# A change to a kernel

A Trainium2 kernel in raw Bass for eight cores. Each change is traced through the code before it is run; then its result is given, and at the end why.

## The inputs

From the reference program:

~~~python
D_MODEL = 1024
BATCH = 16
SEQ = 2048
DEPTH = 1
N_MEM = 256
D_CONV = D_MODEL
CONV_WIDTH = 3
FOX_HEAD_DIM = 128
FOX_HEADS = D_MODEL // FOX_HEAD_DIM
FOX_WIDTH = FOX_HEADS * FOX_HEAD_DIM
XA_HEADS = 4
XA_HEAD_DIM = D_MODEL // XA_HEADS
XA_WIDTH = XA_HEADS * XA_HEAD_DIM
D_FF = -(-8 * D_MODEL // (3 * 256)) * 256
Q_BLOCK = 128
EPS = 1e-6
IN_SPLITS = (D_CONV, D_CONV, D_CONV, FOX_WIDTH, FOX_WIDTH, FOX_WIDTH, XA_WIDTH,
             D_MODEL, D_MODEL, D_MODEL, FOX_HEADS)
IN_COLS = sum(IN_SPLITS)
def setup_inputs(seed: int = 0) -> dict:
    key = jax.random.key(seed)
    ks = jax.random.split(key, 24)
    f32 = jnp.float32
    nrm = lambda k, shape, fan: jax.random.normal(k, shape, f32) * fan ** -0.5
    gain = lambda k, shape: 1.0 + 0.02 * jax.random.normal(k, shape, f32)
    L = DEPTH
    return {
        "x": jax.random.normal(ks[0], (BATCH, SEQ, D_MODEL), f32),
        "mem": jax.random.normal(ks[1], (BATCH, N_MEM, D_MODEL), f32),
        "norm1_g": gain(ks[2], (L, D_MODEL)),
        "w_in": nrm(ks[3], (L, D_MODEL, IN_COLS), D_MODEL),
        "conv_w": nrm(ks[4], (L, CONV_WIDTH, D_CONV), CONV_WIDTH),
        "conv_b": 0.02 * jax.random.normal(ks[5], (L, D_CONV), f32),
        "fox_f_bias": 2.0 + 2.0 * jax.random.uniform(ks[6], (L, FOX_HEADS), f32),
        "fox_q_g": gain(ks[7], (L, FOX_HEAD_DIM)),
        "fox_k_g": gain(ks[8], (L, FOX_HEAD_DIM)),
        "mem_norm_g": gain(ks[9], (L, D_MODEL)),
        "w_mem_kv": nrm(ks[10], (L, D_MODEL, 2 * XA_WIDTH), D_MODEL),
        "xa_q_g": gain(ks[11], (L, XA_HEAD_DIM)),
        "xa_k_g": gain(ks[12], (L, XA_HEAD_DIM)),
        "w_br_conv": nrm(ks[13], (L, D_CONV, D_MODEL), D_CONV),
        "w_br_fox": nrm(ks[14], (L, FOX_WIDTH, D_MODEL), FOX_WIDTH),
        "w_br_xa": nrm(ks[15], (L, XA_WIDTH, D_MODEL), XA_WIDTH),
        "w_o": nrm(ks[16], (L, D_MODEL, D_MODEL), D_MODEL),
        "norm2_g": gain(ks[17], (L, D_MODEL)),
        "w_ffn_in": nrm(ks[18], (L, D_MODEL, 2 * D_FF), D_MODEL),
        "w_ffn_out": nrm(ks[19], (L, D_FF, D_MODEL), D_FF),
    }
~~~

## The kernel

This version passes the check below. Parts that the changes do not touch are left out, as marked.

~~~python
import math
from contextlib import ExitStack
import numpy as np
import concourse.bass as bass
import concourse.mybir as mybir
from concourse.bass_utils import run_bass_kernel_spmd
F32 = mybir.dt.float32
BF16 = mybir.dt.bfloat16
AF = mybir.ActivationFunctionType
ALU = mybir.AluOpType
N_CORES = 8
D = 1024
S = 2048
NB = 2
NT = S // 128
KC = D // 128
NMEM = 256
DFF = 2816
NF = DFF // 128
IN_COLS = 10248
OFF_CB, OFF_CC, OFF_CV, OFF_FQ, OFF_FK, OFF_FV, OFF_XQ, OFF_GA, OFF_GB, OFF_GC, OFF_FF = (
    0, 1024, 2048, 3072, 4096, 5120, 6144, 7168, 8192, 9216, 10240)
EPS = 1e-6
NEG = -30000.0
V_STEP = 130
V_END = 8 * NT * V_STEP
BOUNDARY_SHARE = 3.0
SCALE_FOX = 1.0 / math.sqrt(128.0)
SCALE_XA = 1.0 / 16.0
GATE_OFF = {"fox": OFF_GB, "conv": OFF_GA, "xa": OFF_GC}
FOX_BLOCKS = [(qb, j) for qb in range(4) for j in range(4 * qb + 4)]
class Engine:
    def __init__(self, e):
        self.e = e
        self.passed = {}
    def wait_ge(self, sem, value):
        if self.passed.get(id(sem), 0) < value:
            self.passed[id(sem)] = value
            self.e.wait_ge(sem, value)
def weave(main, side, every):
    out = []
    side = list(side)
    n = 0
    for chunk in main:
        out.append(chunk)
        n += 1
        if side and n % every == 0:
            out.append(side.pop(0))
    return out + side
def norm_front(i):
    return [("nsq", i), ("nln", i), ("nrs", i), ("xn", i)]
def turned_by_dma(i):
    which, b, t = i
    return which == "1" and b > 0 or which == "2" and t >= 8
def norm_back(i):
    return [("dtr", i)] if turned_by_dma(i) else [("tr", i), ("tre", i)]
def order_norm1(b):
    out = []
    for t in range(NT):
        loads_ = range(3) if t == 0 else range(t + 2, min(t + 3, NT))
        out.append([("xload", ("1", b, n)) for n in loads_] + norm_front(("1", b, t))
                   + (norm_back(("1", b, t - 1)) if t else []))
    out.append(norm_back(("1", b, NT - 1)))
    return out
def order_v(b):
    out = []
    for t in range(NT):
        out.append(([("vones", b)] if t == 0 else []) + [("mm", ("v", b, t, 0)), ("vev0", (b, t)), ("mm", ("v", b, t, 1)), ("vev1", (b, t)),
                    ("wf", (b, t))])
    return out
def order_first_head(b):
    units = [(which, T) for T in range(4) for which in (0, 1)]
    decay = {1: [("lfadd", b), ("lfexp", b), ("lfln", b)], 3: [("dz", b), ("dzev", b)],
             4: [("dc", b), ("dcev", b)], 5: [("de", b), ("deev", b), ("bias", b)]}
    out = []
    for u in range(len(units) + 1):
        chunk = []
        if u < len(units):
            k = ("kq", b, 0) + units[u]
            chunk += [("mm", k), ("sq", k)] + ([("kqn", k)] if units[u][0] == 0 else [])
        if u > 0:
            k = ("kq", b, 0) + units[u - 1]
            chunk += [("ss", k), ("rln", k), ("rs", k)] + ([("kqn", k)] if units[u - 1][0] == 1 else [])
        out.append(chunk + decay.get(u, []))
    return out
def fox_filler(b, h):
    out = []
    due = {}
    def add(key, behind):
        out.append([("part", key)])
        out.append([("mm", key)])
        for late, what in behind:
            due.setdefault(len(out) - 1 + late, []).extend(what)
    def unit(which, T):
        k = ("kq", b, h + 1, which, T)
        if which == 0:
            add(k, [(0, [("sq", k), ("kqn", k)]), (2, [("ss", k), ("rln", k), ("rs", k)])])
        else:
            add(k, [(0, [("sq", k)]), (2, [("ss", k), ("rln", k)]), (3, [("rs", k), ("kqn", k)])])
    for T in range(4):
        k = (b, h, T)
        if h < 7:
            unit(0, T)
        add(("cc",) + k, [(0, [("ccev", k)])])
        taps = [("tap2", k)], [("tap1", k)], [("tap0", k)]
        if h < 7:
            behind = [(1, taps[0]), (2, taps[1]), (3, taps[2])]
        else:
            behind = [(1, taps[0] + taps[1]), (2, taps[2])]
        add(("cv",) + k, [(0, [("uhead", k), ("umul", k)])] + behind)
        if h < 7:
            unit(1, T)
        add(("cb",) + k, [(0, [("yconv", k)])])
    for n in sorted(due):
        if n < len(out):
            out[n] = [s for s in due[n] if s[0] == "ss"] + out[n] + [s for s in due[n] if s[0] != "ss"]
        else:
            out.append(due[n])
    return out
def order_fox(b):
    seq = [(h, i) for h in range(8) for i in range(len(FOX_BLOCKS))]
    out = [[("qk", (b, 0, 0)), ("exp", (b, 0, 0)), ("qk", (b, 0, 1)), ("exp", (b, 0, 1))]]
    late = []
    for h in range(8):
        filler = fox_filler(b, h)
        share = [BOUNDARY_SHARE if j == 4 * qb + 3 else 1.0 for qb, j in FOX_BLOCKS]
        total, so_far, given = sum(share), 0.0, 0
        for i, (qb, j) in enumerate(FOX_BLOCKS):
            chunk = [("pv", (b, h, i))] + (late.pop(0) if late else [])
            if j == 4 * qb + 3:
                k = (b, h, qb)
                chunk += [("orec", k), ("onorm", k + (0,)), ("onorm", k + (1,))]
                late = [[("ytr", k), ("yfox", k)]]
            n = h * len(FOX_BLOCKS) + i + 2
            if n < len(seq):
                chunk += [("qk", (b,) + seq[n]), ("exp", (b,) + seq[n])]
            so_far += share[i]
            upto = round(len(filler) * so_far / total)
            for piece in filler[given:upto]:
                chunk += piece
            given = upto
            out.append(chunk)
    return out + late
def order_merge(b, name):
    out = []
    for f in range(KC):
        for T in range(4):
            k = (name, b, f, T)
            chunk = [("mm", ("gate",) + k), ("gsig", k), ("mm", ("proj",) + k), ("gmul", k)]
            if name != "fox":
                chunk.append(("madd", k))
            out.append(chunk)
    return out
def order_mem(b):
    i = [("m", b, t) for t in range(2)]
    out = [norm_front(i[0]), norm_front(i[1]), norm_back(i[0]), norm_back(i[1])]
    for hx in range(4):
        k = [("mk", b, hx, c) for c in range(2)]
        out.append([("mm", k[0]), ("sq", k[0]), ("mm", k[1]), ("sq", k[1])])
        out.append([("ss", ("mk", b, hx)), ("rln", ("mk", b, hx)), ("rs", ("mk", b, hx)),
                    ("kqn", k[0]), ("kqn", k[1])])
    for half in range(2):
        for mt in range(2):
            out.append([("mm", ("mv", b, half, mt)), ("mvev", (b, half, mt))])
    return out
def xq_products(b, hx, T):
    return [step for c in range(2) for step in (("mm", ("xq", b, hx, c, T)), ("sq", ("xq", b, hx, c, T)))]
def xq_norm(b, hx, T):
    k = ("xq", b, hx, T)
    return [("ss", k), ("rln", k), ("rs", k)] + [("kqn", ("xq", b, hx, c, T)) for c in range(2)]
def order_xa(b):
    seq = [(hx, T) for hx in range(4) for T in range(4)]
    out = []
    for n in range(1, len(seq) + 2):
        chunk = []
        if n < len(seq):
            chunk += xq_products(b, *seq[n])
        if 0 <= n - 1 < len(seq):
            for mc in range(2):
                k = (b,) + seq[n - 1] + (mc,)
                chunk += [("xqk", k), ("xexp", k)]
        if n >= 2:
            k = (b,) + seq[n - 2]
            chunk += [("xl", k), ("xlln", k), ("xlrec", k)]
            for c in range(2):
                chunk += [("xpv", k + (c,)), ("yxa", k + (c,))]
        if n < len(seq):
            chunk += xq_norm(b, *seq[n])
        out.append(chunk)
    return out
def order_wo(b):
    def mms(t):
        return [("mm", ("wo", b, t, 0)), ("mm", ("wo", b, t, 1))]
    def sums(t):
        i = ("2", b, t)
        return [("woadd", (b, t, 0)), ("woadd", (b, t, 1)), ("x1st", (b, t)), ("nsq", i), ("nln", i), ("nrs", i)]
    out = [mms(0) + mms(1) + sums(0)]
    for t in range(NT):
        chunk = []
        if t + 2 < NT:
            chunk += mms(t + 2)
        if t + 1 < NT:
            chunk += sums(t + 1)
        chunk.append(("xn", ("2", b, t)))
        if t + 5 < NT:
            chunk.append(("xload", ("2", b, t + 5)))
        if t:
            chunk += norm_back(("2", b, t - 1))
        out.append(chunk)
    out.append(norm_back(("2", b, NT - 1)))
    return out
def order_ffn_in(b, hb):
    out = []
    for f in range(NF):
        for T2 in range(2):
            k = (b, hb, f, T2)
            out.append([("mm", ("fg",) + k), ("silu", k), ("mm", ("fu",) + k), ("fmul", k)])
    return out
def order_ffn_out(b, hb):
    tiles = [(half, tl) for half in range(2) for tl in range(8)]
    out = [[("yload", (b, hb) + tiles[n]) for n in range(3)]]
    for n, tile in enumerate(tiles):
        k = (b, hb) + tile
        out.append(([("yload", (b, hb) + tiles[n + 3])] if n + 3 < len(tiles) else [])
                   + [("mm", ("fo",) + k), ("foadd", k), ("ost", k)])
    return out
def order_all():
    chunks = []
    for b in range(NB):
        if b == 0:
            n1 = order_norm1(0)
            v = order_v(0)
            chunks += n1[:3] + v[:1] + [[("cols", 0), ("colsev", 0)]] + weave(n1[3:], v[1:], 1)
        else:
            chunks += order_v(b)
        chunks += order_first_head(b) + order_fox(b)
        merge = order_merge(b, "fox")
        chunks += merge[:28] + [[("xload", ("m", b, 0)), ("xload", ("m", b, 1))]] + merge[28:]
        merge = order_merge(b, "conv")
        chunks += weave(merge[:28], order_mem(b), 1) + weave(merge[28:], [xq_products(b, 0, 0), xq_norm(b, 0, 0)], 1)
        xa, merge = order_xa(b), order_merge(b, "xa")
        chunks += xa[:-2] + merge[:1] + xa[-2:-1] + merge[1:2] + xa[-1:]
        chunks += [[("xload", ("2", b, t)) for t in range(5)]] + merge[2:]
        wo = order_wo(b)
        chunks += wo[:10] + weave(order_ffn_in(b, 0), wo[10:], 5)
        rest = order_ffn_out(b, 0) + order_ffn_in(b, 1) + order_ffn_out(b, 1)
        chunks += weave(rest, order_norm1(b + 1), 4) if b + 1 < NB else rest
    return [step for chunk in chunks for step in chunk]
def build_program():
    nc = bass.Bass("TRN2", target_bir_lowering=False)
    def din(name, shape):
        return nc.dram_tensor(name, shape, F32, kind="ExternalInput").ap()
    x_d = din("x", [NB * S, D])
    mem_d = din("mem", [NB * NMEM, D])
# ... lines 255 to 275 left out
    out_d = nc.dram_tensor("out", [NB * S, D], F32, kind="ExternalOutput").ap()
# ... lines 277 to 282 left out
    def stationary_chunks(kind, b, rest, p, src, c0):
        return {(kind, b) + rest + (p,): (8, src[:, c0 + p * 256:c0 + (p + 1) * 256])}
# ... lines 285 to 306 left out
    def chunks_of(k):
# ... lines 308 to 313 left out
        if what == "kq":
            _, b, h, which, T = k
            return [("kq"[which], b, h // 2)]
        if what in ("xq", "mk"):
            return [k[:3]]
# ... lines 319 to 330 left out
    def cast_key(c):
        if c[0] in ("fg", "fu"):
            return (c[0], c[3])
        return (c[0],) + c[3:] if c[0] == "fo" else None
    loads = sorted(opens, key=lambda c: (opens[c], chunks_of(steps[opens[c]][1]).index(c)))
    casts = []
    for c in loads:
        if cast_key(c) and cast_key(c) not in casts:
            casts.append(cast_key(c))
    cast_of = {cast_key(c): c for c in reversed(loads) if cast_key(c)}
    scratch = {key: nc.dram_tensor("w_" + "_".join(str(x) for x in key), [128, 2048], BF16, kind="Internal").ap()
               for key in casts}
    W_PLACES = [("B", i) for i in range(6)], [("U", i) for i in range(4)], [("Z", i) for i in range(5)]
    w_place, w_value, w_free = {}, {}, {}
    w_count, held = {}, {}
    for c in loads:
        what, b = c[0], c[1]
        if c == ("k", b, 0) and b:
            for place_ in W_PLACES[1]:
                held[place_] = (steps.index(("mm", ("fu", b - 1, 1, NF - 1, 1))), None)
# ... lines 351 to 353 left out
        allowed = (W_PLACES[1] if what in ("k", "q") else W_PLACES[0] + W_PLACES[2]
                   if what in ("fg", "fu", "fo") or what == "v" and b else W_PLACES[0])
        p = min(allowed, key=lambda x: held.get(x, (-1, None))[0])
        w_free[c] = held.get(p)
        assert w_free[c] is None or w_free[c][0] < opens[c]
        w_place[c] = p
        held[p] = (closes[c], c)
        w_count[p] = w_count.get(p, 0) + 16
        w_value[c] = w_count[p]
    place, before = {}, {}
    users = {}
    def take(step, ring, at, freed_by):
        place[step] = at
        before[step] = users.get((ring, at))
        users[(ring, at)] = freed_by
    turn = {}
    def next_of(name, of):
        turn[name] = turn.get(name, -1) + 1
        return of[turn[name] % len(of)]
    TR = 7
# ... lines 374 to 379 left out
    G_RING = ("G", (5, 6, 7))
    mm_ring = {"kq": G_RING, "cc": G_RING, "cv": G_RING, "cb": G_RING, "mk": ("mk", (4, 5)), "mv": ("mk", (4, 5)),
               "wo": ("wo", (3, 4, 5, 6)), "fg": ("F", (0, 1, 2)), "fu": ("F", (0, 1, 2))}
    XA_RING = ("X", (4, 5, 6, 7))
    begun = set()
    for step in steps:
# ... lines 386 to 393 left out
        elif kind == "tr":
            take(step, "bank", TR, ("tre", k))
        elif kind == "wf" and k[1] == 0:
            take(step, "bank", 4, ("lfadd", k[0]))
        elif kind in ("dz", "dc", "de"):
# ... lines 399 to 407 left out
        elif kind == "xl":
            take(step, "bank", next_of(*XA_RING), ("xlln", k))
        elif kind == "pv" and FOX_BLOCKS[k[2]][1] == 0:
            qb = FOX_BLOCKS[k[2]][0]
            take(step, "bank", 3, ("onorm", (k[0], k[1], qb, 0)))
# ... lines 413 to 429 left out
        elif kind == "rln":
            end = k if k[0] == "kq" else k[:3] + (1,) + k[3:]
            if k[0] != "kq" or k[3] == 1:
                take(step, "tmp", next_of("tmp01", (0, 1)), ("kqn", end))
        elif kind == "xlln":
# ... lines 435 to 476 left out
    with ExitStack() as es:
        def sb(name, shape, dt):
            return es.enter_context(nc.sbuf_tensor(name, shape, dt))
        def ps(name, shape, dt):
            return es.enter_context(nc.psum_tensor(name, shape, dt))
        def semaphore(name):
            return es.enter_context(nc.semaphore(name))
        sem = {kind: semaphore("s_" + kind) for kind in per_kind if kind not in ("part", "xload", "yload", "x1st", "ost", "dtr")}
        s_dtr = [semaphore(f"dtr{i}") for i in range(2)]
        s_w = {p: semaphore(f"dw{p[0]}{p[1]}") for ps_ in W_PLACES for p in ps_}
        s_x = [semaphore(f"dx{i}") for i in range(5)]
        s_y = [semaphore(f"dy{i}") for i in range(4)]
        s_gt, s_wf = semaphore("dgt"), semaphore("dwf")
        s_cast = [semaphore("dcast0"), semaphore("dcast1")]
        s_consta, s_constb = semaphore("dconstA"), semaphore("dconstB")
        s_rawcols = semaphore("s_rawcols")
        s_ones, s_ident = semaphore("s_ones"), semaphore("s_ident")
        def at(kind, what):
            return sem[kind], nth[(kind, what)]
        def transposed(i):
            if turned_by_dma(i):
                s, value = dtr_value[i]
                return s_dtr[s], value
            return at("tre", i)
        regions = [sb("R0", [128, 16384], BF16), sb("R1", [128, 16384], BF16)]
        fm = [r[:].rearrange("p (a b) -> p a b", a=KC) for r in regions]
        VYC = sb("VYC", [128, V_END + 16384], BF16)
# ... lines 504 to 507 left out
        W = sb("W", [128, 6 * 2048], BF16)
# ... lines 509 to 542 left out
        def H(b):
            return fm[b % 2]
        def G(b):
            return fm[(b + 1) % 2]
        def V_tile(h, j):
            c0 = (h * NT + j) * V_STEP
            return VYC[:, c0:c0 + 129]
        def o_block(q):
            return bank[3 + q // 2][:, (q % 2) * 129:(q % 2 + 1) * 129]
        def o_pair(half):
            return bank[3 + half][:, 0:258].rearrange("p (a b) -> p a b", b=129)
        def yfox_tile(h):
            c0 = (h - 1) * NT * V_STEP
            return Q0[:] if h == 0 else VYC[:, c0:c0 + 2048]
        def yq_tile(k):
            t = tmps[place[("orec", k)]]
            return t[:, 0:256].bitcast(BF16), t[:, 256:260]
        def chunk_tile(c):
            where, i = w_place[c]
            if where == "B":
                flat = W[:, i * 2048:(i + 1) * 2048]
            elif where == "U":
                flat = regions[(c[1] + 1) % 2][:, 8192 + i * 2048:8192 + (i + 1) * 2048]
            else:
                flat = VYC[:, 22528 + i * 2048:22528 + (i + 1) * 2048]
            return flat.rearrange("p (a b) -> p a b", a=4 if c[0] in ("v", "wo", "mv", "fo") else 8)
        def col(i):
            return cols[:, i:i + 1]
        def kq_tile(b, which, h):
            s = 2 * (h % 2) + which
            return regions[(b + 1) % 2][:, s * 2048:(s + 1) * 2048]
        def key_scales(h, T):
            return key_scale[:, (h % 2) * NT + T * 4:(h % 2) * NT + T * 4 + 4]
        def xq_tile(hx):
            c0 = 8192 + (hx % 2) * 4096
            return VYC[:, c0:c0 + 4096].rearrange("p (a b) -> p a b", a=2)
        def tcols(T):
            return slice(T * 512, (T + 1) * 512)
        def norm_dst(i):
            which, b, t = i
            return (memT_v if which == "m" else H(b))[:, :, t * 128:(t + 1) * 128]
        def rms_tile(step):
            return tmps[place[step]]
        def slot_of_norm(i):
            return sts[place[("nsq", i)]]
        def tmp_of(kind, k):
            return tmps[place[(kind, k)]]
# ... lines 590 to 594 left out
        def sync_program(e):
# ... lines 596 to 598 left out
            for step in steps:
                kind, k = step
                if kind == "xload":
                    which, b, t = k
                    if gain_no[(which, b)] > n_gain:
                        if n_gain:
                            e.wait_ge(*at("xn", final_xn[n_gain]))
# ... lines 606 to 608 left out
                    free = before[step]
                    if free and free[0] == "xn":
                        e.wait_ge(*at(*free))
                    if value > 16:
                        e.wait_ge(s_x[s], value - 16)
                    src = (mem_d[b * NMEM + t * 128:b * NMEM + (t + 1) * 128, :] if which == "m"
                           else x_d[b * S + t * 128:b * S + (t + 1) * 128, :])
                    if free and free[0] == "x1st":
                        e.wait_ge(*at("xn", ("2",) + free[1]))
                    if s >= 3:
# ... lines 619 to 626 left out
                elif kind == "dtr":
                    which, b, t = k
                    e.wait_ge(*at("xn", k))
                    if which == "1":
                        e.wait_ge(*at("mm", ("wo", b - 1, NT - 1, 1)))
                    else:
# ... lines 633 to 663 left out
        def pool_program(e):
            e = Engine(e)
            def cast(keys, s):
                for key in keys:
                    kcn, src = chunks[cast_of[key]]
                    dst = scratch[key][:, 0:kcn * 2048 // (4 if key[0] in ("v", "wo", "mv", "fo") else 8)]
                    nc.gpsimd.dma_start(out=dst.rearrange("p (a b) -> p a b", a=kcn),
                                        in_=src.rearrange("(kc p) n -> p kc n", p=128)).then_inc(s, 16)
# ... lines 672 to 674 left out
            for c in loads:
# ... lines 676 to 687 left out
                if c == ("v", 0, 1, 1):
                    src = w_in[:, OFF_FF:OFF_FF + 8].rearrange("(kc p) n -> p kc n", p=128)
                    nc.gpsimd.dma_start(out=wf_sb[:], in_=src).then_inc(s_wf, 16)
                if c[0] in ("k", "q", "cc", "cv", "cb") and c[1] == 0 and c[2]:
                    cast(ffn_left[:4], s_cast[0])
                    ffn_left = ffn_left[4:]
                if c[0] in ("gate", "proj") and c[1] == 0:
                    cast(others_left[:4], s_cast[1])
                    others_left = others_left[4:]
# ... lines 697 to 699 left out
        N_CONSTB = 16 * 11
        def tensor_program(e):
            e = Engine(e)
            def group(out, pairs, s):
                n = len(pairs)
                for i, (l, r) in enumerate(pairs):
                    m = nc.tensor.matmul(out, lhsT=l, rhs=r, start=(i == 0), stop=(i == n - 1))
                m.then_inc(s, 1)
            def operands(k):
# ... lines 709 to 732 left out
                if what == "kq":
                    _, b, f, which, T = k
                elif what == "xq":
                    _, b, hx, f, T = k
# ... lines 737 to 748 left out
            for step in steps:
                kind, k = step
                free = before.get(step)
                if kind in ("ss", "tr", "wf", "dz", "dc", "de", "cols", "qk", "xqk", "xpv", "xl", "pv", "ytr") and free:
                    e.wait_ge(*at(*free))
                if kind in ("part", "mm"):
# ... lines 755 to 790 left out
                elif kind == "ss":
# ... lines 792 to 798 left out
                    for tile in tiles:
                        e.wait_ge(*at(*tile))
                    if k[0] == "kq" and k[3] == 0:
                        for i in range(4):
                            m = nc.tensor.matmul(bank[place[step]][:, i:i + 1],
# ... lines 804 to 853 left out
                elif kind == "pv":
                    b, h, i = k
                    qb, j = FOX_BLOCKS[i]
                    p = pbs[place[("exp", k)]]
                    if j == 0 and before[("pv2", k)]:
                        e.wait_ge(*at(*before[("pv2", k)]))
                    e.wait_ge(*at("exp", k))
                    e.wait_ge(*at("vones", b))
                    e.wait_ge(*at("vev1", (b, j)))
                    for q in range(max(j - 4 * qb, 0), 4):
                        m = nc.tensor.matmul(o_block(q), lhsT=p[:, q * 128:(q + 1) * 128], rhs=V_tile(h, j),
                                             start=(j == 0 and q % 2 == 0), stop=(j == 4 * qb + q),
                                             skip_group_check=True)
                    m.then_inc(sem["pv"], 1)
# ... lines 868 to 893 left out
        def scalar_program(e):
# ... lines 895 to 906 left out
            for step in steps:
# ... lines 908 to 931 left out
                elif kind == "tre":
                    which, b, t = k
                    e.wait_ge(*at("tr", k))
                    if which == "2":
                        e.wait_ge(*at("mm", ("gate", "xa", b, 7, 3)))
                    elif which == "m":
                        e.wait_ge(*at("mm", ("proj", "fox", b, 7, 3)))
                    act(out=norm_dst(k), in_=bank_tr[:], func=AF.Copy).then_inc(sem["tre"], 1)
# ... lines 940 to 965 left out
                elif kind == "rln":
                    n = NMEM if k[0] == "mk" else 512
                    e.wait_ge(*at("ss", k))
                    if free:
                        e.wait_ge(*at(*free))
                    if k[0] == "kq" and k[3] == 0:
                        _, b, h, _, T = k
                        if h >= 2 or b:
                            e.wait_ge(*at("exp", (b, h - 2, 39) if h >= 2 else (b - 1, h + 6, 39)))
                        act(out=key_scales(h, T), in_=bank[place[("ss", k)]][:, 0:4], func=AF.Ln, scale=1.0 / 128,
# ... lines 976 to 979 left out
                elif kind == "rs":
                    n = NMEM if k[0] == "mk" else 512
                    e.wait_ge(*at("rln", k))
                    if k[0] == "kq" and k[3] == 0:
                        t = key_scales(k[2], k[4])
                        act(out=t, in_=t, func=AF.Exp, scale=-0.5).then_inc(sem["rs"], 1)
# ... lines 986 to 1039 left out
        def vector_program(e):
# ... lines 1041 to 1045 left out
            for step in steps:
                kind, k = step
                free = before.get(step)
                if kind == "xn":
                    which, b, t = k
                    s, value = xt_value[("xload", k)]
                    e.wait_ge(s_gt, 16 * gain_no[(which, b)])
                    e.wait_ge(*at("nrs", k))
                    if free:
                        e.wait_ge(*(transposed(free[1]) if free[0] == "dtr" else at(*free)))
                    if which == "2":
                        e.wait_ge(*at("woadd", (b, t, 1)))
                    else:
# ... lines 1059 to 1112 left out
                elif kind == "kqn":
                    what = k[0]
                    e.wait_ge(*at("colsev", 0))
                    if what == "kq":
                        _, b, h, which, T = k
                        r = ("rln", k)
                        dst, g, n = kq_tile(b, which, h)[:, tcols(T)], col(38), 512
                        if h >= 2:
                            e.wait_ge(*at("qk", (b, h - 2, 39)))
# ... lines 1122 to 1128 left out
                    else:
# ... lines 1130 to 1134 left out
                        else:
                            e.wait_ge(*at("mm", ("proj", "fox", b, 7, 3)))
                    if what == "kq" and which == 0:
                        e.wait_ge(*at("mm", k))
                        e.wait_ge(*at("sq", k))
# ... lines 1140 to 1161 left out
                elif kind == "yfox":
                    b, h, qb = k
                    e.wait_ge(*at("ytr", k))
                    if h == 0 and b:
                        for s in range(4):
                            e.wait_ge(s_y[s], ost_value[(b - 1, s)])
# ... lines 1168 to 1265 left out
            def _(e):
                sync_program(e)
            @block.scalar
            def _(e):
                scalar_program(e)
            @block.vector
            def _(e):
                vector_program(e)
            @block.tensor
            def _(e):
                tensor_program(e)
            @block.gpsimd
            def _(e):
                pool_program(e)
    return nc
_NC_CACHE = {}
def _consts():
    ident = np.eye(128, dtype=np.float32)
    s = np.arange(128)
    utri = (s[:, None] <= s[None, :]).astype(np.float32)
    j = s // 8
    h = s % 8
    same_h = h[:, None] == h[None, :]
    mjj = (same_h & (j[:, None] < j[None, :])).astype(np.float32)
    mjji = (same_h & (j[:, None] <= j[None, :])).astype(np.float32)
    mneg = np.where(s[:, None] > s[None, :], NEG, 0.0).astype(np.float32)
    return {"c_ident": ident, "c_utri": utri, "c_mjj": mjj, "c_mjji": mjji, "c_mneg": mneg}
# ... lines 1293 to 1330 left out
~~~

## The check

Each version is built for the chip and then run in the instruction-level simulator with its race detector on. The run must end, and the outputs must be finite and agree with the reference within bounds. A version can fail by a data race, a semaphore race, a deadlock, NaN or inf, wrong values, a read of memory that it has not written, or a refusal by the build. The simulator fills memory that was never written with NaN and refuses most reads of bytes that still belong to an earlier tile.

## Change 1, to the kernel above

~~~diff
--- before.py
+++ after.py
@@ -51,7 +51,7 @@
     return [("nsq", i), ("nln", i), ("nrs", i), ("xn", i)]
 def turned_by_dma(i):
     which, b, t = i
-    return which == "1" and b > 0 or which == "2" and t >= 8
+    return which == "1" and b > 0 or which == "2" and t >= 4 or which == "m"
 def norm_back(i):
     return [("dtr", i)] if turned_by_dma(i) else [("tr", i), ("tre", i)]
 def order_norm1(b):
~~~

### Trace

1. The diff has one hunk, in `turned_by_dma`. For `which == "2"` the threshold moves from `t >= 8` to `t >= 4`, so tiles 4 to 7 of each batch leave the PE/ACT path (`tr`, `tre`, bank 7) for `dtr` on the sync queue. The new `or which == "m"` moves both memory tiles of each batch there too. Touched: `s_dtr[0..1]`, `dtr_value`, `sem["tr"]`, `sem["tre"]`, bank `TR`, the `xn` output slots, `H(b)` and `memT_v`.

2. Precedence. The expression parses as `("1" and b > 0) or ("2" and t >= 4) or "m"`. For ("m",0,0) it is true, for ("1",0,t) false, for ("2",0,3) false, for ("2",0,4) true. `norm_back` therefore gives `[("dtr", ("m", 0, 0))]`, and `order_mem` emits it as its third chunk.

3. Operand legality for "m". `norm_dst` returns `memT_v[:, :, t*128:(t+1)*128]` for "m", the same block count as `H(b)`. The DMA transpose needs 2-byte data, an SBUF destination and HWDGE issue, by the Trainium skill's DMA page. An issue from sync meets the last; the `dma` line itself is left out. All `dtr` steps go through one program, so the page's warning about two transpose streams does not newly arise from the printed lines.

4. "2", tiles 4 to 7. `order_wo` chunk t carries `sums(t+1)`, `xn(t)`, `xload(t+5)`, `norm_back(t-1)`. At t=5 the sync queue sees `x1st` of 6, `xload` of 10, then `dtr` of 4. At t=8 it sees `dtr` of 7, and `wo[:10]` ends at exactly t=8, so tile 7 is issued before `order_ffn_in(b, 0)`. Reuse of an `xn` slot is keyed `free[0] == "dtr"` through `transposed`, which follows the function. How PE's products wait on tiles 4 to 7 over two semaphores is left out. No order failure shows in the printed part.

5. Waits removed with `tre` for "m". The ACT code had two destination guards: for "2", `e.wait_ge(*at("mm", ("gate", "xa", b, 7, 3)))`; for "m", `e.wait_ge(*at("mm", ("proj", "fox", b, 7, 3)))`. The two destinations have different last readers: `H(b)` is read by the gate products up to gate xa, while the memory area is free after the fox projection. What does the sync branch do instead?

6. The sync branch: `e.wait_ge(*at("xn", k))`, then `if which == "1":` waits on `("wo", b - 1, NT - 1, 1)`, then a bare `else:`. Before the change only "1" and "2" could reach it, so that `else:` is the "2" arm, and now "m" falls into it. Its body is left out. For "2" the transpose overwrites `H(b)`, whose last gate readers are the xa gate products, so a safe guard there is `("gate", "xa", b, 7, 3)` or something later. An arm that already told "m" apart would have had no use in the old code.

7. Follow that wait for b=0. Step order: fox merge, then `weave(merge[:28], order_mem(0), 1)` with the conv merge, then `order_xa`, then the xa merge, whose last gate product is gate xa 7 3. The sync queue reaches `dtr ("m",0,0)`, has `xn` satisfied, and stops on gate xa (0,7,3). It issues nothing later.

8. The PE runs in the same step order. `mm ("mk",0,0,0)` comes right after the two memory transposes and takes `memT_v` as an operand, so it has to wait for the `dtr` of "m". Its exact line is left out. Sync waits on PE, and PE waits on sync: a cycle. Even without the PE's wait on memory, `xload ("2",0,0)` would sit behind the blocked `dtr`, and the memory keys would be unwritten.

9. Could the cycle be broken elsewhere? The first `dtr` in the old program was "2" at t=8, after gate xa had been issued; nothing there depended on its place. ACT and DVE cannot advance PE past `mk`. The batch-1 copy would repeat the same knot.

10. Other possibility: if PE's wait names `at("tre", ("m", b, 1))` directly, the key no longer exists and the build stops. That line is hidden. Less likely too is a race on tiles 4 to 7 if only the last tile's semaphore is waited for.

11. Weighing: the strongest printed evidence is the two-way `if which == "1" … else` in the sync branch against a third kind whose guard differed on ACT. That wait belongs to a product behind the memory keys, so the forecast is a hang in batch 0 at the first memory transpose, ahead of any possible race at the "2" tiles.

Verdict before the run: it deadlocks (chance of passing: 10 in 100).

### Result

The version deadlocked.

~~~text
DeadlockException: Deadlock detected!
simulate(): machine quiescent with 5 timeline(s) still parked — deadlock:
  Core 0: PE waits for SP, SP waits for PE.
  Core 0: PE is stuck at I-15407 (EventSemaphore, just before kernel.py:788): dtr1 (Sem158) is 0 and must be >= 16. SP I-99 (DmaTransposeAnt, kernel.py:635) would add 16, but comes 3 instructions after I-96, where SP is stuck; 21 more instructions would add to it.
  Core 0: SP is stuck at I-96 (EventSemaphore, just before kernel.py:635): s_mm (Sem107) is 266 and must be >= 427. PE I-15416 (Matmult, kernel.py:788) would add 1, but comes 9 instructions after I-15407, where PE is stuck; 1069 more instructions would add to it.
  Core 0: ACT is stuck at I-2447 (EventSemaphore, just before kernel.py:964): s_mm (Sem107) is 266 and must be >= 267. PE I-15416 (Matmult, kernel.py:788) would add 1, but comes 9 instructions after I-15407, where PE is stuck; 1069 more instructions would add to it.
  Core 0: DVE is stuck at I-7223 (EventSemaphore, just before kernel.py:1180): s_gsig (Sem142) is 37 and must be >= 38. ACT I-2453 (Activation, kernel.py:1004) would add 1, but comes 6 instructions after I-2447, where ACT is stuck; 154 more instructions would add to it.
  Core 0: PL is stuck at I-29517 (EventSemaphore, just before kernel.py:687): s_mm (Sem107) is 266 and must be >= 268. PE I-15416 (Matmult, kernel.py:788) would add 1, but comes 9 instructions after I-15407, where PE is stuck; 1069 more instructions would add to it.
~~~

## Trying a fix

Steps 6 to 8 found the circular wait: SP's 427 is `("gate", "xa", 0, 7, 3)`, PE's 267 is `("mk", 0, 0, 0)`, which needs `dtr1` from SP. The `"m"` arm needs ACT's old guard, count 256. PE meets no earlier `dtr0` wait; as a precaution tile 1 also follows tile 0's completion.

~~~diff
--- before.py
+++ after.py
@@ -630,4 +630,8 @@
                     if which == "1":
                         e.wait_ge(*at("mm", ("wo", b - 1, NT - 1, 1)))
+                    elif which == "m":
+                        e.wait_ge(*at("mm", ("proj", "fox", b, 7, 3)))
+                        if t:
+                            e.wait_ge(*transposed(("m", b, t - 1)))
                     else:
                         e.wait_ge(*at("mm", ("gate", "xa", b, 7, 3)))
~~~

The fox projection at count 256 precedes every `mk` product, so SP can issue both memory transposes. With the wait for tile 0 before tile 1, the `dtr1` count vouches for both tiles, and SP alone orders that wait. Tiles 4 to 7 of `"2"` keep the gate guard. The remaining risk is a race there, since the operand waits and the semaphore pacing of the sync branch are left out. It weighs moderately. Chance of passing: 77 in 100.

The patched version passed the check.

The run confirms that count 256 is a sufficient guard and that both memory tiles can stay on `dtr`; it was not run on a chip. The patch cures the circular wait. The `if t:` wait rests on a guess at the left-out operand waits: an unmet first wait on `dtr1` does not exclude one on `dtr0` behind it. No run tested it alone, and it gives up any overlap of the two memory transposes. Waiting for both tiles in PE would be another place.

## Why change 1 failed

On in-order queues, a guard that a step waits for must be reachable without that step's own result. The code's program order and its semaphore waits give this rule. Before the change only "1" and "2" reached the sync branch, so its bare `else:` served one kind, and the memory tiles went through `tre` with their own ACT guard, already met at that point. A chip would hang too: the Trainium skill's page on hangs names unsatisfiable semaphore waits as a cause.

The trace in hindsight. The forecast was right. Step 6 decided it, with step 7: "m" falls into the "2" arm.

Step 8, "comes right after the two memory transposes": one conv-merge chunk of two `mm` steps lies between. "the memory keys would be unwritten": without PE's wait, `mk` would run on a `memT_v` that does not yet hold the memory tiles, and PE could go on to the gate product, releasing SP.

Steps 6 to 8 rested on the left-out `else:` body and on PE's left-out wait. The first result settles both: the arm waits for that gate, and PE does wait on `dtr1`. Step 10's missing key did not stop the build. The patched version keeps `t >= 4` and the memory transposes and passed, so the race that step 10 feared on tiles 4 to 7 does not occur in it, and step 3's operand legality for "m" holds.

To carry over. When a predicate starts routing a new kind of tile into a branch with an `else:` written for another kind, check which count that arm waits for, and whether the waiting queue's own result is needed before the other engine's in-order queue can reach that count.
